# Start-up of the first tile: constants merged with the first input block into one load, opening loads and splits reordered, first matmul pair resequenced, SBUF layout adjusted

A Trainium2 kernel in raw Bass, reviewed for correctness before it was run.

## The reference

~~~python
import jax, jax.numpy as jnp
from jax import lax
import numpy as np
D_MODEL = 1024
BATCH = 1
SEQ = 2048
DEPTH = 1
DEC_BATCH = 8
DEC_SEQ = 4
PAST_LEN = 16384
PAGE_SIZE = 128
W_A = D_MODEL // 2
HGRN_EXPAND = 128
H_A = W_A // HGRN_EXPAND
DK = HGRN_EXPAND
DV = W_A // H_A
CHUNK = 32
W_B = D_MODEL // 2
POOL_WINDOWS = (2, 4, 8, 16)
N_POOL_GROUPS = len(POOL_WINDOWS)
G_B = W_B // N_POOL_GROUPS
POOL_BUF = max(POOL_WINDOWS) - 1
D_IN = 4 * W_A + 2 * W_B + 2 * D_MODEL
EPS = 1e-6
kernel_name = 'hgrn2_pool_gated_hybrid_step'
def _rmsnorm(x, g):
    x32 = x.astype(jnp.float32)
    y = x32 * lax.rsqrt(jnp.mean(x32 * x32, axis=-1, keepdims=True) + EPS)
    return (y * g.astype(jnp.float32)).astype(x.dtype)
def _hgrn2_chunked(q, k, v, logf, s0):
    B, T, H, _ = q.shape
    C = CHUNK if T >= CHUNK else T
    n = -(-T // C)
    pad = n * C - T
    def to_chunks(a):
        a = jnp.pad(a, ((0, 0), (0, pad), (0, 0), (0, 0)))
        return a.reshape(B, n, C, H, a.shape[-1]).transpose(1, 0, 3, 2, 4)
    qc, kc, vc, gc = to_chunks(q), to_chunks(k), to_chunks(v), to_chunks(logf)
    causal = jnp.tril(jnp.ones((C, C), dtype=bool))
    def step(S, blk):
        qb, kb, vb, gb = blk
        b = jnp.cumsum(gb, axis=2)
        ref = b[:, :, C // 2:C // 2 + 1]
        b_last = b[:, :, C - 1:C]
        scores = jnp.einsum('bhtd,bhsd->bhts', qb * jnp.exp(b - ref), kb * jnp.exp(ref - b))
        scores = jnp.where(causal, scores, 0.0)
        o = (jnp.einsum('bhts,bhsv->bhtv', scores, vb)
             + jnp.einsum('bhtd,bhdv->bhtv', qb * jnp.exp(b), S))
        S = (jnp.exp(b_last[:, :, 0])[..., None] * S
             + jnp.einsum('bhsd,bhsv->bhdv', kb * jnp.exp(b_last - b), vb))
        return S, o
    S, o = lax.scan(step, s0, (qc, kc, vc, gc))
    o = o.transpose(1, 0, 3, 2, 4).reshape(B, n * C, H, -1)[:, :T]
    return o, S
def _multiscale_pool(u, buf, pos0):
    B, T, _ = u.shape
    u32 = u.astype(jnp.float32)
    ext = jnp.concatenate([buf.astype(jnp.float32), u32], axis=1)
    cs = jnp.concatenate([jnp.zeros((B, 1, W_B), jnp.float32), jnp.cumsum(ext, axis=1)], axis=1)
    pos = pos0 + jnp.arange(T)
    outs = []
    for gi, w in enumerate(POOL_WINDOWS):
        lo, hi = gi * G_B, (gi + 1) * G_B
        s = cs[:, POOL_BUF + 1:POOL_BUF + 1 + T, lo:hi] - cs[:, POOL_BUF + 1 - w:POOL_BUF + 1 - w + T, lo:hi]
        cnt = jnp.minimum(pos + 1, w).astype(jnp.float32)
        outs.append(s / cnt[None, :, None])
    return jnp.concatenate(outs, axis=-1) - u32
def _layer(x, s0, buf0, pos0, lb, norm_g, w_in, hgrn_norm_g, w_proj_a, w_pool, pool_scale, w_proj_b, w_out):
    B, T, _ = x.shape
    dt = x.dtype
    h = _rmsnorm(x, norm_g)
    z = h @ w_in
    q, f, i, g_a, u, g_b, m_a, m_b = jnp.split(
        z, np.cumsum([W_A, W_A, W_A, W_A, W_B, W_B, D_MODEL]).tolist(), axis=-1)
    fgate = lb + (1.0 - lb) * jax.nn.sigmoid(f.astype(jnp.float32))
    logf = jnp.log(fgate)
    kin = 1.0 - fgate
    qf = jax.nn.silu(q.astype(jnp.float32)) * (DK ** -0.5)
    hd = lambda a: a.reshape(B, T, H_A, -1)
    o, s_new = _hgrn2_chunked(hd(qf), hd(kin), hd(i.astype(jnp.float32)), hd(logf), s0)
    o = _rmsnorm(o, hgrn_norm_g) * jax.nn.silu(hd(g_a.astype(jnp.float32)))
    y_a = o.reshape(B, T, W_A).astype(dt) @ w_proj_a
    pooled = _multiscale_pool(u, buf0, pos0).reshape(B, T, N_POOL_GROUPS, G_B)
    mixed = jnp.einsum('btgc,gcd->btgd', pooled, w_pool.astype(jnp.float32)).reshape(B, T, W_B)
    yb = mixed * pool_scale.astype(jnp.float32) * jax.nn.silu(g_b.astype(jnp.float32))
    y_b = yb.astype(dt) @ w_proj_b
    merged = jax.nn.sigmoid(m_a) * y_a + jax.nn.sigmoid(m_b) * y_b
    out = x + merged @ w_out
    new_buf = jnp.concatenate([buf0.astype(dt), u], axis=1)[:, -POOL_BUF:]
    return out, s_new, new_buf
def setup_inputs(seed: int = 0) -> dict:
    key = jax.random.key(seed)
    ks = jax.random.split(key, 14)
    nrm = lambda k, s: jax.random.normal(k, s, jnp.float32)
    return {
        'x_prompt': nrm(ks[0], (BATCH, SEQ, D_MODEL)),
        'x_sample': nrm(ks[1], (DEC_BATCH, DEC_SEQ, D_MODEL)),
        'state_hgrn': 0.5 * nrm(ks[2], (DEPTH, DEC_BATCH, H_A, DK, DV)),
        'state_pool': nrm(ks[3], (DEPTH, DEC_BATCH, POOL_BUF, W_B)),
        'norm_g': 1.0 + 0.02 * nrm(ks[4], (DEPTH, D_MODEL)),
        'w_in': nrm(ks[5], (DEPTH, D_MODEL, D_IN)) * D_MODEL ** -0.5,
        'lb_logits': 0.1 * nrm(ks[6], (DEPTH + 1, W_A)),
        'hgrn_norm_g': 1.0 + 0.02 * nrm(ks[7], (DEPTH, DV)),
        'w_proj_a': nrm(ks[8], (DEPTH, W_A, D_MODEL)) * W_A ** -0.5,
        'w_pool': nrm(ks[9], (DEPTH, N_POOL_GROUPS, G_B, G_B)) * G_B ** -0.5,
        'pool_scale': 1.0 + 0.1 * nrm(ks[10], (DEPTH, W_B)),
        'w_proj_b': nrm(ks[11], (DEPTH, W_B, D_MODEL)) * W_B ** -0.5,
        'w_out': nrm(ks[12], (DEPTH, D_MODEL, D_MODEL)) * D_MODEL ** -0.5,
        'final_norm_g': 1.0 + 0.02 * nrm(ks[13], (D_MODEL,)),
    }
def reference(x_prompt, x_sample, state_hgrn, state_pool, norm_g, w_in, lb_logits, hgrn_norm_g,
              w_proj_a, w_pool, pool_scale, w_proj_b, w_out, final_norm_g):
    lbs = jnp.cumsum(jax.nn.softmax(lb_logits.astype(jnp.float32), axis=0), axis=0)
    yp, ys = x_prompt, x_sample
    hp, pp, hs, ps = [], [], [], []
    for l in range(DEPTH):
        s0p = jnp.zeros((BATCH, H_A, DK, DV), jnp.float32)
        b0p = jnp.zeros((BATCH, POOL_BUF, W_B), x_prompt.dtype)
        yp, s_p, b_p = _layer(yp, s0p, b0p, 0, lbs[l], norm_g[l], w_in[l], hgrn_norm_g[l],
                              w_proj_a[l], w_pool[l], pool_scale[l], w_proj_b[l], w_out[l])
        ys, s_s, b_s = _layer(ys, state_hgrn[l].astype(jnp.float32), state_pool[l], PAST_LEN, lbs[l],
                              norm_g[l], w_in[l], hgrn_norm_g[l], w_proj_a[l], w_pool[l],
                              pool_scale[l], w_proj_b[l], w_out[l])
        hp.append(s_p.astype(state_hgrn.dtype)); pp.append(b_p.astype(state_pool.dtype))
        hs.append(s_s.astype(state_hgrn.dtype)); ps.append(b_s.astype(state_pool.dtype))
    y_prompt = _rmsnorm(yp, final_norm_g)
    y_sample = _rmsnorm(ys, final_norm_g)
    return (y_prompt, y_sample, jnp.stack(hp), jnp.stack(pp), jnp.stack(hs), jnp.stack(ps))
_drawn_inputs = setup_inputs
def setup_inputs(seed=0):
    import zlib
    import numpy as np
    out = dict(_drawn_inputs(seed))
    spreads = {}
    factors = {}
    for name, (base, spread) in spreads.items():
        noise = np.random.default_rng([zlib.crc32(name.encode()), seed]).standard_normal(out[name].shape)
        drawn = base * np.exp(spread * noise) if base else spread * noise
        out[name] = __import__('jax').numpy.asarray(drawn.astype(out[name].dtype))
    for name, factor in factors.items():
        out[name] = (out[name] * factor).astype(out[name].dtype)
    return out
~~~

## The kernel before

This version passed the check below.

Parts that the change does not touch are left out, as marked.

~~~python
from contextlib import ExitStack
import numpy as np
import concourse.bass as bass
from concourse import mybir
F32 = mybir.dt.float32
F32R = mybir.dt.float32r
U32 = mybir.dt.uint32
ALU = mybir.AluOpType
ACT = mybir.ActivationFunctionType
P = 128
D = 1024
KD = D // P
SEQ = 2048
NB, NT = 8, 4
SAMPLE = NB * NT
T = 416
TILES = (SEQ + SAMPLE) // T
H = 4
G = 4
CHUNK = 32
NG = 3
PT = T - SAMPLE
BUF = 15
WINDOWS = (2, 4, 8, 16)
EPS = 1e-6
QSCALE = float(P) ** -0.5
RAW = 3
RING = 4
AHEAD = RING - 1
EARLY = 4
WARM = 3
FIRST = EARLY + 2
UNITS = [(kind, h) for h in range(H) for kind in "fqig"]
UNITS += [(kind, g) for g in range(G) for kind in "ub"]
UNITS += [("ma", 0), ("mb", 0)]
for _j in range(1, KD):
    UNITS += [("ma", _j), ("mb", _j), ("y", _j - 1)]
UNITS += [("y", KD - 1)]
UNITS += [("out", _j) for _j in range(KD)]
NU = len(UNITS)
SLOT = {u: s for s, u in enumerate(UNITS)}
ACCS = []
for _kind, _i in UNITS:
    ACCS += [("ya", _i), ("yb", _i)] if _kind == "y" else [(_kind, _i)]
NA = len(ACCS)
ACC = {a: n for n, a in enumerate(ACCS)}
NZ = 4
LAST_ACC = [ACC[("yb", i)] if kind == "y" else ACC[(kind, i)] for kind, i in UNITS]
MIX_SLOT = {22: 0, 23: 1, 25: 2, 26: 3}
MEANS_SPLIT = {19 + 2 * g: g for g in range(G)}
XSQ_SLOT = {29 + k: k for k in range(KD)}
XALL, XNORM = 38, 46
H_SLOT = {47 + k: k for k in range(KD)}
SCALED = [(kind, i) for kind, i in UNITS if kind in ("f", "q", "g", "b", "ma", "mb")]
POOLED = 2
SUMMED = 4 - POOLED
B4_USES, B5_USES = [], []
for _s in range(NU):
    for _h in range(H):
# ... lines 60 to 63 left out
        if _s == 4 * _h + 9:
            B5_USES.append(("o", _h))
B5_MIDDLE = [(_use, _h) for _use, _h in B5_USES if _use == "o" or _h >= POOLED]
PLACES = [(0, 1, 2, 3), (2, 3, 0, 1), (3, 1, 2, 0)]
C_NG, C_GN, C_PS, C_FG, C_LB = 0, 8, 9, 13, 21
C_N = 29
Y_ORDER = [k for _, k in sorted([(4 * h + 13, h) for h in range(H)]
                                + [(s + 0.5, 4 + g) for s, g in MIX_SLOT.items()])]
REST_SLOT = {SLOT[("y", j)] + (2 if j == 4 else 1): j for j in range(KD)}
MASKS = 26
SMASKS = 10
ZEROED = 9
LN_EXP = "natural_log_exp_and_others"
LB_STEPS = 8
KJ = 5
DQ, DG, DR0, DR1, DK, C_FAC = 0, 4, 5, 8, 10, 14
LOWER, UPPER = slice(0, P // 2), slice(P // 2, P)
TAIL = [slice(0, T // 2), slice(T // 2, T)]
RC_FIRST = G + 1
SPLIT_SOONER = [4 * _h + 5 for _h in range(H)]
SPLIT_MEANS = 25
SPLIT_SAMPLE = [4 * _h + 7 for _h in range(H)]
OUTPUT_SLOT = (5, 6, 7, 9)
def step_kernel(nc, xT, w_all, consts, w_pool, s_in, buf_in, yT, sp_out, pp_out, ss_out, ps_out):
    with ExitStack() as ctx:
        start = (int(nc.sbuf_base) + 63) // 64 * 64
        top = [start]
        def put(name, shape, dt=F32, at=None, parts=P):
            size = 4 * int(np.prod(shape))
            if at is None:
                at = top[0]
                top[0] += (size + 31) // 32 * 32
            return nc.alloc_sbuf_tensor_at(name, [parts, *shape], dt, offset=at)
        def region(size):
            at = top[0]
            top[0] += (size + 31) // 32 * 32
            return at
        B = 4 * T
        BS = (B + 255) // 256 * 256
        def begin_at(offset):
            top[0] += (offset - top[0]) % 256
        wraw = [put(f"wraw{i}", [D]) for i in range(RAW - 1)]
        whi = [put(f"whi{i}", [D], F32R) for i in range(RING)]
        wlo = [put(f"wlo{i}", [D], F32R) for i in range(RING)]
        begin_at(64)
        h_at = region(2 * KD * BS)
        hhi = [put(f"hhi{k}", [T], F32R, h_at + k * BS) for k in range(KD)]
        hlo = [put(f"hlo{k}", [T], F32R, h_at + (KD + k) * BS) for k in range(KD)]
        pads = [h_at + k * BS + B for k in range(2 * KD)]
        def pad(name, shape):
            assert 4 * int(np.prod(shape)) <= BS - B
            return put(name, shape, F32, pads.pop())
        y_at = region(2 * KD * BS)
        yhi = [put(f"yhi{k}", [T], F32R, y_at + k * BS) for k in range(KD)]
        ylo = [put(f"ylo{k}", [T], F32R, y_at + (KD + k) * BS) for k in range(KD)]
        begin_at(160)
        r1 = region(16 * B)
        mhi = [put(f"mhi{k}", [T], F32R, r1 + k * B) for k in range(KD)]
        mlo = [put(f"mlo{k}", [T], F32R, r1 + (KD + k) * B) for k in range(KD)]
        r2 = region(KD * B)
        xin = put("xin", [KD, T], F32, r2)
        own = region(2 * B)
        hg = [r1 + i * B for i in range(16)] + [r2 + i * B for i in range(8)] + [own, own + B]
        names = ["b", "d", "dl", "e1", "e2", "e4", "e30", "e31", "q20", "q21", "ga0", "ga1", "ga2", "os",
                 "osq", "rst", "og0", "og1", "sf0", "sf1", "qf0", "qf1", "kin0", "kin1", "vt", "logf"]
        buf = {n: put("h_" + n, [T], F32, at) for n, at in zip(names, hg)}
        sf = [buf["sf0"], buf["sf1"]]
        qf = [buf["qf0"], buf["qf1"]]
        kin = [buf["kin0"], buf["kin1"]]
        ga = [buf["ga0"], buf["ga1"], buf["ga2"]]
        e3 = [buf["e30"], buf["e31"]]
        q2 = [buf["q20"], buf["q21"]]
        og = [buf["og0"], buf["og1"]]
        kt = put("kt", [T], F32, hg[names.index("logf")])
        vt, logf, bc, dd, dl = buf["vt"], buf["logf"], buf["b"], buf["d"], buf["dl"]
        e1, e2, e4 = buf["e1"], buf["e2"], buf["e4"]
        o_sb, osq, rst = buf["os"], buf["osq"], buf["rst"]
        r3 = region(10 * B + 128)
        gA = [put(f"gA{i}", [T], F32, r3 + a * B) for i, a in enumerate((0, 2, 4))]
        gB = [put(f"gB{i}", [T], F32, r3 + a * B) for i, a in enumerate((1, 3, 5))]
# ... lines 144 to 146 left out
        h0 = [put(f"h0_{k}", [T], F32, r3 + k * B) for k in range(KD)]
        bg_own = region(B)
        bg = [put("bg0", [T], F32, bg_own), put("bg1", [T], F32, r3 + 4 * B), put("bg2", [T], F32, r3 + 5 * B)]
        pa = put("pa", [BUF + T], F32, r3 + 6 * B)
# ... lines 151 to 155 left out
        yrs = put("yrs", [T], F32, r3 + 8 * B)
        xsq_at = region(2 * B)
        xsq = [put(f"xsq{i}", [T], F32, xsq_at + i * B) for i in range(2)]
        xacc_at = region(B)
        xacc = put("xacc", [T], F32, xacc_at)
        sqh_at = region(B)
        sqh = put("sqh", [T], F32R, sqh_at)
        sql = put("sql", [T], F32R, r3 + 6 * B)
        xrs = xsq[0]
        xr_at = region(KD * B)
        xres = put("xres", [KD, T], F32, xr_at)
        s0 = [put(f"s0_{i}", [NB, P], F32, at) for i, at in enumerate((r3 + 4 * 4 * P, y_at + (KD + 5) * BS))]
        snew = [put(f"snew{i}", [NB, P], F32, at) for i, at in enumerate((r3 + 4 * B, xr_at + 4 * NB * P))]
        ktm_at = region(4 * 4 * P)
        ktm = put("ktm", [4, P], F32, ktm_at)
        ks = put("ks", [P], F32R, ktm_at + 3 * 4 * P)
# ... lines 172 to 174 left out
        vtm = put("vtm", [4, P])
        wraw.append(put(f"wraw{RAW - 1}", [D]))
        vms = [put(f"vms{i}", [4, P], F32R, y_at + 4 * BS + 4 * 4 * P * i) for i in range(2)]
        xrs0 = put("xrs0", [T], F32, xr_at + (KD - 1) * B)
        wraw0 = [put(f"wraw0_{i}", [D], F32, xr_at + 4 * D * i) for i in range(EARLY - RAW)]
        kj_at = top[0]
        qr0 = put("qr0", [NG, 3, CHUNK])
        qr1 = put("qr1", [NG, 2, CHUNK])
        kj4 = put("kj4", [NG, 4, CHUNK])
        q4 = [put(f"q4_{i}", [NG, 4, CHUNK]) for i in range(2)]
        wph, wplo = put("wph", [G, P], F32R, kj_at), put("wplo", [G, P], F32R, kj_at + 4 * G * P)
        assert kj_at + 8 * G * P <= top[0]
        pooled_hi = [put(f"pooled_hi{i}", [T], F32R, hg[names.index(n)]) for i, n in enumerate(("e1", "e2"))]
        pooled_lo = [put(f"pooled_lo{i}", [T], F32R, hg[names.index(n)]) for i, n in enumerate(("e4", "e30"))]
        fac = put("fac", [NG, C_FAC])
        fset = put("fset", [NG, C_FAC])
        dec = put("dec", [NG, C_FAC])
        at_sb = put("at_sb", [T])
        ats = pad("ats", [SAMPLE])
        carry = put("carry", [H, P])
        EXT = BUF + T
        ext = put("ext", [G, EXT])
        exts_size = 4 * G * NB * (BUF + NT)
        pas_size = 4 * NB * (BUF + NT)
        exts = put("exts", [G, NB, BUF + NT], F32, xsq_at)
        pas = put("pas", [NB, BUF + NT], F32, xsq_at + exts_size)
        pbs = put("pbs", [NB, BUF + NT], F32, xsq_at + exts_size + pas_size)
        assert exts_size + 2 * pas_size <= 3 * B
        wpl = put("wpl", [G, P])
        cst = pad("cst", [C_N])
        smask = put("smask", [T])
        smask_s = pad("smask_s", [SAMPLE])
        cmask = put("cmask", [NG, P])
        cmask_s = pad("cmask_s", [NB, NT])
        bmask = pad("bmask", [NB])
        sel = [pad(f"sel{r}", [NB, NT]) for r in range(2)]
        ones = put("ones", [P], F32, sqh_at)
        ones_r = put("ones_r", [P], F32R)
        ident = put("ident", [P])
        lb = pad("lb", [8, H])
        eps_t = pad("eps_t", [1])
        rc = put("rc", [G, BUF])
        ptmp = pad("ptmp", [BUF])
        assert top[0] <= nc.sbuf_usable_end, (top[0], nc.sbuf_usable_end)
        lb0, oml, noml = lb[:, 0], lb[:, 1], lb[:, 2]
        Z = [ctx.enter_context(nc.psum_tensor(f"Z{i}", [P, 512], F32)) for i in range(NZ)]
        B4, B5, B6, B7 = [ctx.enter_context(nc.psum_tensor(f"B{i}", [P, 512], F32)) for i in range(4, 8)]
        k_mem = nc.dram_tensor("k_blocks", (T, P), F32, kind="Internal").ap()
        v_mem = nc.dram_tensor("v_blocks", (T, P), F32, kind="Internal").ap()
        def sem(name):
            return ctx.enter_context(nc.semaphore(name))
        w_landed = [sem(f"w_landed{i}") for i in range(RAW)]
        w0_landed = [sem(f"w0_landed{i}") for i in range(EARLY - RAW)]
        x0_landed = [sem(f"x0_landed{i}") for i in range(4)]
        xin_landed, xres_landed, cst_landed = sem("xin_landed"), sem("xres_landed"), sem("cst_landed")
        wpl_landed = sem("wpl_landed")
        s0_landed, buf_landed = [sem(f"s0_landed{i}") for i in range(2)], sem("buf_landed")
        y_stored, snew_stored, ends_stored = sem("y_stored"), sem("snew_stored"), sem("ends_stored")
        acc_done, tk_done, sc_done = sem("acc_done"), sem("tk_done"), sem("sc_done")
        p_done, o_done, ssq_done, mix_done = sem("p_done"), sem("o_done"), sem("ssq_done"), sem("mix_done")
        xssq_done = sem("xssq_done")
        whi_made, sq_made, sg_made, sb_made = sem("whi_made"), sem("sq_made"), sem("sg_made"), sem("sb_made")
        logf_made, exp_made, osq_made, rst_made = sem("logf_made"), sem("exp_made"), sem("osq_made"), sem("rst_made")
        xsq_made, xrs_made, hhi_made = sem("xsq_made"), sem("xrs_made"), sem("hhi_made")
        yhi_made, mhi_made, ysq_made, yrs_made = sem("yhi_made"), sem("mhi_made"), sem("ysq_made"), sem("yrs_made")
        lbe_made = sem("lbe_made")
        w_half_landed = [sem(f"w_half_landed{i}") for i in range(2)]
        whi_half_made, wlo_half_made = sem("whi_half_made"), sem("wlo_half_made")
        LEFT, RIGHT = slice(0, D // 2), slice(D // 2, D)
        wlo_made, kin_made, b_made, d_made = sem("wlo_made"), sem("kin_made"), sem("b_made"), sem("d_made")
# ... lines 245 to 292 left out
        def raw(t, n):
            return wraw0[n - RAW] if first(t) and RAW <= n < EARLY else wraw[(t * NU + n) % RAW]
        def raw_landed(engine, t, n):
            if first(t) and n < RAW:
                engine.wait_ge(w_landed[n], 16)
            elif first(t) and n < EARLY:
                engine.wait_ge(w0_landed[n - RAW], 16)
            else:
# ... lines 301 to 305 left out
        def p_value(t, last, h, i):
            return t * H + h * (3 if last else 1) + i + 1
        def k_value(t, last, h):
            return 32 * t * H + (16 if last else 32) * (h + 1)
        def win_value(t, last, g, level, sample=False):
            before = sum(range(1, g + 1)) * (2 if last else 1)
            return t * 10 + before + (2 * level + sample if last else level) + 1
        def pooled_value(t, last, g):
            return t * G + g + 1
        block = ctx.enter_context(nc.Block())
        @block.sync
        def _(sp):
            for i in range(4):
                sp.dma_start(xin[:, 2 * i:2 * i + 2, :], xT[0, :, 2 * i:2 * i + 2, :]).then_inc(x0_landed[i], 16)
                if i == 0:
                    for n in range(2):
                        sp.dma_start(wraw[n][:, LEFT], w_all[n, :, LEFT]).then_inc(w_half_landed[n], 16)
                elif i < 3:
                    sp.dma_start(wraw[i - 1][:, RIGHT], w_all[i - 1, :, RIGHT]).then_inc(w_landed[i - 1], 16)
            for n in range(2, RAW):
                sp.dma_start(wraw[n][:], w_all[n]).then_inc(w_landed[n], 16)
            for n in range(RAW, EARLY):
                sp.dma_start(wraw0[n - RAW][:], w_all[n]).then_inc(w0_landed[n - RAW], 16)
            sp.dma_start(wpl[:], w_pool).then_inc(wpl_landed, 16)
            for n in range(EARLY, FIRST):
                sp.wait_ge(wlo_made, n - RAW + 1)
                sp.dma_start(wraw[n % RAW][:], w_all[n]).then_inc(w_landed[n % RAW], 16)
            def tile(t, last):
                for s in range(NU):
                    for h in range(H):
# ... lines 336 to 342 left out
                    if first(t) and s == 9:
                        weights(t, s - 1)
                    if (s + RAW < NU or not last) and not (first(t) and (s + RAW < FIRST or s == 8)):
                        weights(t, s)
                    if s == 29 and not last:
                        sp.wait_ge(ylo_made, nth(t, 8, 7))
                        sp.dma_start(xin[:], xT[t + 1]).then_inc(xin_landed, 16)
                    if s == 13 and not first(t):
                        y_store(t - 1)
                    if s == 6 and last:
                        sp.wait_ge(yall_made, t)
                        sp.dma_start(s0[0][:], s_in[0]).then_inc(s0_landed[0], 16)
                        sp.wait_ge(acc_done, t * NA)
                        sp.dma_start(s0[1][:], s_in[1]).then_inc(s0_landed[1], 16)
                        sp.wait_ge(h32_made, (TILES - 1) * KD)
                        sp.dma_start(exts[:, :, :, 0:BUF], buf_in).then_inc(buf_landed, 16)
                    if last and s in (13, 17, 21, 25):
                        h = (s - 13) // 4
                        sp.wait_ge(s_made, s_value(t, last, h, NG + NB - 1))
                        sp.dma_start(ss_out[h], snew[min(h, 1)][:]).then_inc(snew_stored, 16)
                        if h < 2:
                            sp.wait_ge(o_done, nth(t, H, h))
                            sp.dma_start(s0[h][:], s_in[h + 2]).then_inc(s0_landed[h], 16)
                    if s == 32:
                        if last:
# ... lines 368 to 370 left out
                        ready = KD - 1 if first(t) else KD
                        sp.dma_start(xres[:, 0:ready, :], xT[t, :, 0:ready, :]).then_inc(xres_landed, 16)
                    if s == 50 and first(t):
                        sp.wait_ge(scaled, len(SCALED))
                        sp.dma_start(xres[:, KD - 1, :], xT[t, :, KD - 1, :]).then_inc(xres_landed, 16)
                if last:
                    sp.dma_start(sp_out, carry[:]).then_inc(ends_stored, 16)
                    sp.wait_ge(ybm_made, nth(t, G, G - 1))
                    sp.dma_start(pp_out, ext[:, :, PT:PT + BUF]).then_inc(ends_stored, 16)
                    sp.dma_start(ps_out, exts[:, :, :, NT:NT + BUF]).then_inc(ends_stored, 16)
                    parts = [(0, 2), (2, 4), (4, 6), (6, 7), (7, KD)]
                    for lo, hi in parts:
                        sp.wait_ge(y_made, t * KD + hi)
                        sp.dma_start(yT[t, :, lo:hi, :], xres[:, lo:hi, :]).then_inc(y_stored, 16)
                    sp.wait_ge(ends_stored, 48)
                    sp.wait_ge(snew_stored, 16 * H)
                    sp.wait_ge(y_stored, 16 * (TILES - 1 + len(parts)))
            def weights(t, s):
                n = s + RAW
                sp.wait_ge(wlo_made, nth(t, NU, s))
                r = (t * NU + n) % RAW
                sp.dma_start(wraw[r][:], w_all[n % NU]).then_inc(w_landed[r], 16)
            def values_out(t, h):
                n = t * H + h
# ... lines 395 to 426 left out
            def y_store(t):
                sp.wait_ge(y_made, nth(t, KD, KD - 1))
                sp.dma_start(yT[t], xres[:]).then_inc(y_stored, 16)
            tile(0, False)
            for t in range(1, TILES - 1):
# ... lines 432 to 434 left out
        def _(pe):
# ... lines 436 to 537 left out
            def outputs(t, last, h):
# ... lines 539 to 562 left out
                mm.then_inc(o_done, 1)
            def product(t, s, acc, blocks):
                opened(t, acc)
                out = Z[ACC[acc] % NZ][:, 0:T]
# ... lines 567 to 577 left out
            def tile(t, last):
                for s, (kind, i) in enumerate(UNITS):
# ... lines 580 to 582 left out
                    if first(t) and s < 3:
                        if s == 0:
                            first_pair()
                        elif s == 2:
                            late_low(s)
                        continue
                    pe.wait_ge(wlo_made, nth(t, NU, s))
                    if kind == "y":
# ... lines 591 to 593 left out
                        product(t, s, ("yb", i), [(k, yhi[k], ylo[k], *ready(k)) for k in range(4, 8)])
                    elif kind == "out" and i < 2:
                        if i == 0:
                            pe.wait_ge(wlo_made, nth(t, NU, s + 1))
# ... lines 598 to 604 left out
                            for u in range(2):
                                part(s + u, Z[ACC[("out", u)] % NZ][:, 0:T], KD - 1, mhi[KD - 1], mlo[KD - 1], False,
                                     True).then_inc(acc_done, 1)
                    elif kind == "out":
                        product(t, s, (kind, i), [(k, mhi[k], mlo[k], None, None) for k in range(KD)])
                    else:
# ... lines 611 to 615 left out
            def first_pair():
                def high(u, k):
                    pe.wait_ge(whi_half_made if k < KD // 2 else whi_made, u + 1)
                    pe.wait_ge(hhi_made, k + 1)
                    pe.matmul(Z[u][:, 0:T], whi[u][:, k * P:(k + 1) * P], hhi[k][:], start=(k == 0), stop=False)
                def low_input(u, k):
                    pe.wait_ge(hlo_made, k + 1)
                    pe.matmul(Z[u][:, 0:T], whi[u][:, k * P:(k + 1) * P], hlo[k][:], start=False, stop=False)
                def low_weights(u, k):
                    pe.wait_ge(wlo_half_made if k < KD // 2 else wlo_made, u + 1)
                    return pe.matmul(Z[u][:, 0:T], wlo[u][:, k * P:(k + 1) * P], hhi[k][:], start=False,
                                     stop=(k == KD - 1))
                for k in range(0, KD, 2):
                    if k == 2:
                        for i in (k, k + 1):
                            for u in range(2):
                                high(u, i)
                                low_weights(u, i)
                            for u in range(2):
                                low_input(u, i)
                        continue
                    for u in range(2):
                        for i in (k, k + 1):
                            high(u, i)
                            low_input(u, i)
                        for i in (k, k + 1):
                            mm = low_weights(u, i)
                        if k == KD - 2:
                            mm.then_inc(acc_done, 1)
            def late_low(u):
                out = Z[u][:, 0:T]
                pe.wait_ge(whi_made, u + 1)
                for k in range(KD):
                    if k == 7:
                        x_squares()
# ... lines 651 to 660 left out
            pe.wait_ge(zeroed, ZEROED)
            for _ in range(WARM):
                pe.matmul(B5[:, 0:PT], ones_r[:].bitcast(F32), at_sb[:, 0:PT], start=True, stop=True)
            tile(0, False)
# ... lines 665 to 668 left out
        def _(act):
# ... lines 670 to 672 left out
            def x_square(t, k):
                if k == 0:
                    act.wait_ge(xin_landed, 16 * t + 16)
                if k >= 3:
                    act.wait_ge(xacc_made, nth(t, KD - 1, k - 3))
                act.activation(xacc[:] if k == 0 else xsq[k % 2][:], xin[:, k, :],
                               ACT.Square).then_inc(xsq_made, 1)
            def first_norm():
# ... lines 681 to 868 left out
                        ins = act.activation(yrs[:, c], yrs[:, c], ACT.Exp, scale=-0.5)
                    ins.then_inc(yrs_made, 1)
            def y_norm(t):
                act.wait_ge(yall_made, t + 1)
                act.activation(yrs[:], yrs[:], ACT.Ln, bias=eps_t[:], scale=1.0 / D).then_inc(yln_made, 1)
                act.wait_ge(yln_made, t + 1)
                act.activation(yrs[:], yrs[:], ACT.Exp, scale=-0.5).then_inc(yrs_made, 1)
            def y_square(t, j):
                act.wait_ge(z_sem("out", j), z_done(t, "out", j))
                if j >= 3:
                    act.wait_ge(yacc_made, nth(t, KD - 1, j - 3))
                act.activation(yacc[:] if j == 0 else ysq[j % 2][:], xres[:, j, :], ACT.Square).then_inc(ysq_made, 1)
            act.dma_start(cst[:], consts).then_inc(cst_landed, 16)
            act.preload_act_table_set(LN_EXP)
            act.wait_ge(zeroed, ZEROED)
            act.wait_ge(cst_landed, 16)
            def weighted_hi(k):
                act.wait_ge(x0_landed[k // 2], 16)
                act.activation(hhi[k][:], xin[:, k, :], ACT.Copy,
                               scale=cst[:, C_NG + k:C_NG + k + 1]).then_inc(hhi_made, 1)
            def square(k):
                act.activation(h0[k][:], xin[:, k, :], ACT.Square).then_inc(xsq_made, 1)
            def split_half(n, c, landed, made):
                act.wait_ge(landed[n], 16)
                act.activation(whi[n][:, c], wraw[n][:, c], ACT.Copy).then_inc(made, 1)
            weighted_hi(0)
            weighted_hi(1)
            split_half(0, LEFT, w_half_landed, whi_half_made)
            split_half(1, LEFT, w_half_landed, whi_half_made)
            square(0)
            weighted_hi(2)
            weighted_hi(3)
            split_half(0, RIGHT, w_landed, whi_made)
            weighted_hi(4)
            weighted_hi(5)
            split_half(1, RIGHT, w_landed, whi_made)
            weighted_hi(6)
            weighted_hi(7)
            square(1)
            split(0, 2)
            for k in range(2, KD):
                square(k)
            act.wait_ge(lb_made, 3)
            act.activation(lb[:, 3:5], lb[:, 3:5], ACT.Exp).then_inc(lbe_made, 1)
            split(0, 3)
            act.wait_ge(acc_done, 1)
# ... lines 915 to 922 left out
        def _(dve):
# ... lines 924 to 943 left out
            def h_block(value, k):
# ... lines 945 to 948 left out
                if k < KD:
                    dve.scalar_tensor_tensor(out=h32[k % 2][:], in0=xin[:, k, :],
                                             scalar=cst[:, C_NG + k:C_NG + k + 1], in1=xrs[:], op0=ALU.mult,
                                             op1=ALU.mult).then_inc(h32_made, 1)
                if k:
# ... lines 954 to 1101 left out
            def residual(t, j):
                if j == 0:
                    dve.wait_ge(xres_landed, 16 * t + 32)
                dve.wait_ge(acc_done, acc_ready(t, "out", j))
                dve.tensor_tensor(xres[:, j, :], z_bank("out", j)[:, 0:T], xres[:, j, :],
                                  ALU.add).then_inc(z_sem("out", j), 1)
            def tile(t, last):
                for s in range(NU):
# ... lines 1110 to 1217 left out
                    for g in range(G):
                        if s == 18 + 2 * g:
                            gated(t, "b", g, bg[g % 3], sb_made, cst[:, C_PS + g:C_PS + g + 1])
                        if s == 18 + 2 * g:
                            means(t, last, g)
# ... lines 1223 to 1265 left out
            def split_squares(src, made, value):
                dve.tensor_copy(sqh[:], src[:]).then_inc(made[0], 1)
                dve.wait_ge(made[0], value)
                dve.tensor_tensor(sql[:], src[:], sqh[:].bitcast(F32), ALU.subtract).then_inc(made[1], 1)
            def output(t, blocks):
                dve.wait_ge(yrs_made, t + 1)
                for j in blocks:
                    dve.scalar_tensor_tensor(out=xres[:, j, :], in0=xres[:, j, :],
                                             scalar=cst[:, C_FG + j:C_FG + j + 1], in1=yrs[:], op0=ALU.mult,
                                             op1=ALU.mult).then_inc(y_made, 1)
            zero = [ext[:, :, 0:BUF], carry[:], at_sb[:], ats[:], fac[:], ktm[:, 3, :], vtm[:, 3, :]]
            for z in zero:
                dve.memset(z, 0.0).then_inc(zeroed, 1)
            dve.memset(eps_t[:], EPS).then_inc(zeroed, 1)
            dve.wait_ge(masks, 1)
            dve.tensor_copy(ones_r[:], ones[:]).then_inc(zeroed, 1)
            l0, l1 = cst[:, C_LB:C_LB + H], cst[:, C_LB + H:C_LB + 2 * H]
            dve.wait_ge(cst_landed, 16)
            dve.tensor_tensor(lb[:, 5], l0, l1, ALU.max).then_inc(lb_made, 1)
            dve.wait_ge(lb_made, 1)
            dve.tensor_tensor(lb[:, 3], l0, lb[:, 5], ALU.subtract).then_inc(lb_made, 1)
            dve.tensor_tensor(lb[:, 4], l1, lb[:, 5], ALU.subtract).then_inc(lb_made, 1)
            def weighted_lo(k):
                dve.wait_ge(hhi_made, k + 1)
                dve.scalar_tensor_tensor(out=hlo[k][:], in0=xin[:, k, :], scalar=cst[:, C_NG + k:C_NG + k + 1],
                                         in1=hhi[k][:].bitcast(F32), op0=ALU.mult,
                                         op1=ALU.subtract).then_inc(hlo_made, 1)
            def scale(kind, i):
                if kind in ("y", "out"):
                    return
                z = z_bank(kind, i)[:, 0:T]
                dve.wait_ge(acc_done, acc_ready(0, kind, i))
                if kind == "i":
                    dve.tensor_tensor(z, z, xrs0[:], ALU.mult).then_inc(v_scaled, 1)
                    dve.wait_ge(v_scaled, i + 1)
                    values(0, i)
                elif kind == "u":
                    dve.tensor_tensor(ext[:, i, BUF:EXT], z, xrs0[:], ALU.mult).then_inc(z_sem(kind, i), 1)
                else:
# ... lines 1305 to 1313 left out
                dve.tensor_scalar(lb[:, 1], lb[:, 0], -1.0, 1.0, ALU.mult, ALU.add).then_inc(lb_made, 1)
                dve.wait_ge(lb_made, 7)
                dve.tensor_scalar(lb[:, 2], lb[:, 1], -1.0, None, ALU.mult).then_inc(lb_made, 1)
            def counts():
                for g in range(G):
                    dve.tensor_scalar(rc[:, g, :], rc[:, g, :], float(WINDOWS[g]), None, ALU.min).then_inc(rc_used, 1)
                dve.wait_ge(rc_used, G)
                dve.reciprocal(rc[:], rc[:]).then_inc(rc_used, 1)
            def split_half(n, c, hi_made, made):
                dve.wait_ge(hi_made, n + 1)
                dve.tensor_tensor(wlo[n][:, c], wraw[n][:, c], whi[n][:, c].bitcast(F32), ALU.subtract).then_inc(made, 1)
            weighted_lo(0)
            weighted_lo(1)
            split_half(0, LEFT, whi_half_made, wlo_half_made)
            split_half(1, LEFT, whi_half_made, wlo_half_made)
            weighted_lo(2)
            weighted_lo(3)
            split_half(0, RIGHT, whi_made, wlo_made)
            weighted_lo(4)
            weighted_lo(5)
            split_half(1, RIGHT, whi_made, wlo_made)
            weighted_lo(6)
            weighted_lo(7)
            for k in range(2, KD):
                dve.wait_ge(xsq_made, k + 1)
                if k > 3:
# ... lines 1340 to 1354 left out
        def _(pool):
# ... lines 1356 to 1430 left out
            for at in (DQ, DR0, DR1, DK):
                step(pool.memset(fset[:, :, at:at + 1], 1.0))
            step(pool.memset(smask[:].rearrange("p (c n) -> p c n", n=CHUNK)[:, :, 0:1], 0.0))
            step(pool.memset(smask_s[:].rearrange("p (c n) -> p c n", n=NT)[:, :, 0:1], 0.0))
# ... lines 1435 to 1448 left out
            step(pool.iota(rc[:], pattern=[[0, G], [1, BUF]], base=1, channel_multiplier=0,
                           allow_small_or_imprecise_dtypes=True))
            assert count[0] == MASKS
            count[0] = 0
            def sample_step(ins):
# ... lines 1454 to 1463 left out
            for r in range(2):
                sample_step(pool.memset(sel[r][:], 0.0))
                sample_step(pool.affine_select(out=sel[r][:], in_=sel[r][:], compare_op=ALU.not_equal, fill=1.0,
                                               base=r * P, pattern=[[-9 * NT, NB], [-1, NT]], channel_multiplier=1))
            assert count[0] == SMASKS
            tile(0, False)
            for t in range(1, TILES - 1):
# ... lines 1471 to 1475 left out
def kernel(x_prompt, x_sample, state_hgrn, state_pool, norm_g, w_in, lb_logits, hgrn_norm_g, w_proj_a, w_pool,
           pool_scale, w_proj_b, w_out, final_norm_g):
    import concourse.bacc as bacc
    from concourse.bass_utils import run_bass_kernel_spmd
    a = [np.asarray(v) for v in (x_prompt, x_sample, state_hgrn, state_pool, norm_g, w_in, lb_logits, hgrn_norm_g,
                                 w_proj_a, w_pool, pool_scale, w_proj_b, w_out, final_norm_g)]
    (xp, xs, sh, spl, ng, win, lbl, hn, wa, wp, psc, wb, wo, fg) = a
    win, wa, wb, wo = win[0], wa[0], wb[0], wo[0]
    x = np.concatenate([xp.reshape(SEQ, D), xs.reshape(SAMPLE, D)]).reshape(TILES, T, KD, P).transpose(0, 3, 2, 1)
    width = D // 2
    first = {"q": 0, "f": width, "i": 2 * width, "g": 3 * width, "u": 4 * width, "b": 5 * width,
             "ma": 6 * width, "mb": 6 * width + D}
    blocks = []
    for kind, i in UNITS:
        if kind == "y":
            blocks.append(np.concatenate([column_block(wa, i * P), column_block(wb, i * P)], axis=1))
        elif kind == "out":
            blocks.append(column_block(wo, i * P))
        else:
            blocks.append(column_block(win, first[kind] + i * P))
    consts = np.concatenate([ng.reshape(KD, P).T, hn.reshape(1, P).T, psc.reshape(G, P).T, fg.reshape(KD, P).T,
                             lbl.reshape(2, H, P).transpose(2, 0, 1).reshape(P, 2 * H)], axis=1)
    arrays = {
        "xT": x, "w_all": np.stack(blocks), "consts": consts, "w_pool": wp[0].transpose(1, 0, 2),
        "s_in": sh[0].transpose(1, 2, 0, 3), "buf_in": spl[0].reshape(NB, BUF, G, P).transpose(3, 2, 0, 1),
    }
    arrays = {n: np.ascontiguousarray(v) for n, v in arrays.items()}
    outs = {"yT": x.shape, "sp_out": (P, H, P), "pp_out": (P, G, BUF), "ss_out": (H, P, NB, P),
            "ps_out": (P, G, NB, BUF)}
    nc = bacc.Bacc("TRN2", target_bir_lowering=False, num_devices=1)
    args = [nc.dram_tensor(n, v.shape, mybir.dt.from_np(v.dtype), kind="ExternalInput").ap()
            for n, v in arrays.items()]
    args += [nc.dram_tensor(n, v, F32, kind="ExternalOutput").ap() for n, v in outs.items()]
    step_kernel(nc, *args)
    r = run_bass_kernel_spmd(nc, [arrays], core_ids=[0]).results[0]
    y = np.asarray(r["yT"]).transpose(0, 3, 2, 1).reshape(SEQ + SAMPLE, D)
    return (
        np.ascontiguousarray(y[:SEQ]).reshape(1, SEQ, D),
        np.ascontiguousarray(y[SEQ:]).reshape(NB, NT, D),
        np.ascontiguousarray(np.asarray(r["sp_out"]).transpose(1, 0, 2)).reshape(1, 1, H, P, P),
        np.ascontiguousarray(np.asarray(r["pp_out"]).transpose(2, 1, 0)).reshape(1, 1, BUF, G * P),
        np.ascontiguousarray(np.asarray(r["ss_out"]).transpose(2, 0, 1, 3)).reshape(1, NB, H, P, P),
        np.ascontiguousarray(np.asarray(r["ps_out"]).transpose(2, 3, 1, 0)).reshape(1, NB, BUF, G * P),
    )
~~~

## The change

The change shortens the time to the first useful matmul. The constants and block 0 of the first input tile now arrive in one SP transfer, into an `xfirst` tensor that covers `cst`, placed directly in front of `xin`, and block 0 of `xin`, while the left halves of the first two weight blocks are issued from the ACT queue. ACT, DVE and PE work in the order in which data lands: block 0, then the left half of weight 0, then block 1. One warm-up matmul is dropped, and `fset` moves into an alignment gap to pay for the new space.

~~~diff
--- before.py
+++ after.py
@@ -27,9 +27,9 @@
 RAW = 3
 RING = 4
 AHEAD = RING - 1
 EARLY = 4
-WARM = 3
+WARM = 2
 FIRST = EARLY + 2
 UNITS = [(kind, h) for h in range(H) for kind in "fqig"]
 UNITS += [(kind, g) for g in range(G) for kind in "ub"]
 UNITS += [("ma", 0), ("mb", 0)]
@@ -83,9 +83,9 @@
 SPLIT_SOONER = [4 * _h + 5 for _h in range(H)]
 SPLIT_MEANS = 25
 SPLIT_SAMPLE = [4 * _h + 7 for _h in range(H)]
 OUTPUT_SLOT = (5, 6, 7, 9)
-def step_kernel(nc, xT, w_all, consts, w_pool, s_in, buf_in, yT, sp_out, pp_out, ss_out, ps_out):
+def step_kernel(nc, xT, w_all, x_first, w_pool, s_in, buf_in, yT, sp_out, pp_out, ss_out, ps_out):
     with ExitStack() as ctx:
         start = (int(nc.sbuf_base) + 63) // 64 * 64
         top = [start]
         def put(name, shape, dt=F32, at=None, parts=P):
@@ -104,8 +104,9 @@
             top[0] += (offset - top[0]) % 256
         wraw = [put(f"wraw{i}", [D]) for i in range(RAW - 1)]
         whi = [put(f"whi{i}", [D], F32R) for i in range(RING)]
         wlo = [put(f"wlo{i}", [D], F32R) for i in range(RING)]
+        fset = put("fset", [NG, C_FAC])
         begin_at(64)
         h_at = region(2 * KD * BS)
         hhi = [put(f"hhi{k}", [T], F32R, h_at + k * BS) for k in range(KD)]
         hlo = [put(f"hlo{k}", [T], F32R, h_at + (KD + k) * BS) for k in range(KD)]
@@ -119,10 +120,14 @@
         begin_at(160)
         r1 = region(16 * B)
         mhi = [put(f"mhi{k}", [T], F32R, r1 + k * B) for k in range(KD)]
         mlo = [put(f"mlo{k}", [T], F32R, r1 + (KD + k) * B) for k in range(KD)]
+        xc_at = region(256) + 128
         r2 = region(KD * B)
+        assert xc_at + 128 == r2
         xin = put("xin", [KD, T], F32, r2)
+        cst = put("cst", [32], F32, xc_at)
+        xfirst = put("xfirst", [32 + T], F32, xc_at)
         own = region(2 * B)
         hg = [r1 + i * B for i in range(16)] + [r2 + i * B for i in range(8)] + [own, own + B]
         names = ["b", "d", "dl", "e1", "e2", "e4", "e30", "e31", "q20", "q21", "ga0", "ga1", "ga2", "os",
                  "osq", "rst", "og0", "og1", "sf0", "sf1", "qf0", "qf1", "kin0", "kin1", "vt", "logf"]
@@ -186,9 +191,8 @@
         assert kj_at + 8 * G * P <= top[0]
         pooled_hi = [put(f"pooled_hi{i}", [T], F32R, hg[names.index(n)]) for i, n in enumerate(("e1", "e2"))]
         pooled_lo = [put(f"pooled_lo{i}", [T], F32R, hg[names.index(n)]) for i, n in enumerate(("e4", "e30"))]
         fac = put("fac", [NG, C_FAC])
-        fset = put("fset", [NG, C_FAC])
         dec = put("dec", [NG, C_FAC])
         at_sb = put("at_sb", [T])
         ats = pad("ats", [SAMPLE])
         carry = put("carry", [H, P])
@@ -200,9 +204,8 @@
         pas = put("pas", [NB, BUF + NT], F32, xsq_at + exts_size)
         pbs = put("pbs", [NB, BUF + NT], F32, xsq_at + exts_size + pas_size)
         assert exts_size + 2 * pas_size <= 3 * B
         wpl = put("wpl", [G, P])
-        cst = pad("cst", [C_N])
         smask = put("smask", [T])
         smask_s = pad("smask_s", [SAMPLE])
         cmask = put("cmask", [NG, P])
         cmask_s = pad("cmask_s", [NB, NT])
@@ -225,9 +228,9 @@
             return ctx.enter_context(nc.semaphore(name))
         w_landed = [sem(f"w_landed{i}") for i in range(RAW)]
         w0_landed = [sem(f"w0_landed{i}") for i in range(EARLY - RAW)]
         x0_landed = [sem(f"x0_landed{i}") for i in range(4)]
-        xin_landed, xres_landed, cst_landed = sem("xin_landed"), sem("xres_landed"), sem("cst_landed")
+        xin_landed, xres_landed, xfirst_landed = sem("xin_landed"), sem("xres_landed"), sem("xfirst_landed")
         wpl_landed = sem("wpl_landed")
         s0_landed, buf_landed = [sem(f"s0_landed{i}") for i in range(2)], sem("buf_landed")
         y_stored, snew_stored, ends_stored = sem("y_stored"), sem("snew_stored"), sem("ends_stored")
         acc_done, tk_done, sc_done = sem("acc_done"), sem("tk_done"), sem("sc_done")
@@ -314,14 +317,13 @@
             return t * G + g + 1
         block = ctx.enter_context(nc.Block())
         @block.sync
         def _(sp):
-            for i in range(4):
+            sp.dma_start(xfirst[:], x_first).then_inc(xfirst_landed, 16)
+            sp.dma_start(xin[:, 1, :], xT[0, :, 1, :]).then_inc(x0_landed[0], 16)
+            for i in range(1, 4):
                 sp.dma_start(xin[:, 2 * i:2 * i + 2, :], xT[0, :, 2 * i:2 * i + 2, :]).then_inc(x0_landed[i], 16)
-                if i == 0:
-                    for n in range(2):
-                        sp.dma_start(wraw[n][:, LEFT], w_all[n, :, LEFT]).then_inc(w_half_landed[n], 16)
-                elif i < 3:
+                if i < 3:
                     sp.dma_start(wraw[i - 1][:, RIGHT], w_all[i - 1, :, RIGHT]).then_inc(w_landed[i - 1], 16)
             for n in range(2, RAW):
                 sp.dma_start(wraw[n][:], w_all[n]).then_inc(w_landed[n], 16)
             for n in range(RAW, EARLY):
@@ -634,8 +636,21 @@
                             for u in range(2):
                                 low_input(u, i)
                         continue
                     for u in range(2):
+                        if k == 0:
+                            for i in (k, k + 1):
+                                high(u, i)
+                                if i == 0 or u:
+                                    low_input(u, i)
+                                if u == 0:
+                                    low_weights(u, i)
+                            if u == 0:
+                                low_input(u, k + 1)
+                            else:
+                                for i in (k, k + 1):
+                                    low_weights(u, i)
+                            continue
                         for i in (k, k + 1):
                             high(u, i)
                             low_input(u, i)
                         for i in (k, k + 1):
@@ -877,29 +892,31 @@
                 act.wait_ge(z_sem("out", j), z_done(t, "out", j))
                 if j >= 3:
                     act.wait_ge(yacc_made, nth(t, KD - 1, j - 3))
                 act.activation(yacc[:] if j == 0 else ysq[j % 2][:], xres[:, j, :], ACT.Square).then_inc(ysq_made, 1)
-            act.dma_start(cst[:], consts).then_inc(cst_landed, 16)
+            for n in range(2):
+                act.dma_start(wraw[n][:, LEFT], w_all[n, :, LEFT]).then_inc(w_half_landed[n], 16)
             act.preload_act_table_set(LN_EXP)
             act.wait_ge(zeroed, ZEROED)
-            act.wait_ge(cst_landed, 16)
+            act.wait_ge(xfirst_landed, 16)
             def weighted_hi(k):
-                act.wait_ge(x0_landed[k // 2], 16)
+                if k:
+                    act.wait_ge(x0_landed[k // 2], 16)
                 act.activation(hhi[k][:], xin[:, k, :], ACT.Copy,
                                scale=cst[:, C_NG + k:C_NG + k + 1]).then_inc(hhi_made, 1)
             def square(k):
                 act.activation(h0[k][:], xin[:, k, :], ACT.Square).then_inc(xsq_made, 1)
             def split_half(n, c, landed, made):
                 act.wait_ge(landed[n], 16)
                 act.activation(whi[n][:, c], wraw[n][:, c], ACT.Copy).then_inc(made, 1)
             weighted_hi(0)
+            split_half(0, LEFT, w_half_landed, whi_half_made)
             weighted_hi(1)
-            split_half(0, LEFT, w_half_landed, whi_half_made)
             split_half(1, LEFT, w_half_landed, whi_half_made)
-            square(0)
             weighted_hi(2)
             weighted_hi(3)
             split_half(0, RIGHT, w_landed, whi_made)
+            square(0)
             weighted_hi(4)
             weighted_hi(5)
             split_half(1, RIGHT, w_landed, whi_made)
             weighted_hi(6)
@@ -1279,9 +1296,9 @@
             dve.memset(eps_t[:], EPS).then_inc(zeroed, 1)
             dve.wait_ge(masks, 1)
             dve.tensor_copy(ones_r[:], ones[:]).then_inc(zeroed, 1)
             l0, l1 = cst[:, C_LB:C_LB + H], cst[:, C_LB + H:C_LB + 2 * H]
-            dve.wait_ge(cst_landed, 16)
+            dve.wait_ge(xfirst_landed, 16)
             dve.tensor_tensor(lb[:, 5], l0, l1, ALU.max).then_inc(lb_made, 1)
             dve.wait_ge(lb_made, 1)
             dve.tensor_tensor(lb[:, 3], l0, lb[:, 5], ALU.subtract).then_inc(lb_made, 1)
             dve.tensor_tensor(lb[:, 4], l1, lb[:, 5], ALU.subtract).then_inc(lb_made, 1)
@@ -1322,10 +1339,10 @@
             def split_half(n, c, hi_made, made):
                 dve.wait_ge(hi_made, n + 1)
                 dve.tensor_tensor(wlo[n][:, c], wraw[n][:, c], whi[n][:, c].bitcast(F32), ALU.subtract).then_inc(made, 1)
             weighted_lo(0)
+            split_half(0, LEFT, whi_half_made, wlo_half_made)
             weighted_lo(1)
-            split_half(0, LEFT, whi_half_made, wlo_half_made)
             split_half(1, LEFT, whi_half_made, wlo_half_made)
             weighted_lo(2)
             weighted_lo(3)
             split_half(0, RIGHT, whi_made, wlo_made)
@@ -1495,9 +1512,10 @@
             blocks.append(column_block(win, first[kind] + i * P))
     consts = np.concatenate([ng.reshape(KD, P).T, hn.reshape(1, P).T, psc.reshape(G, P).T, fg.reshape(KD, P).T,
                              lbl.reshape(2, H, P).transpose(2, 0, 1).reshape(P, 2 * H)], axis=1)
     arrays = {
-        "xT": x, "w_all": np.stack(blocks), "consts": consts, "w_pool": wp[0].transpose(1, 0, 2),
+        "xT": x, "w_all": np.stack(blocks),
+        "x_first": np.concatenate([consts, np.zeros((P, 32 - C_N), consts.dtype), x[0, :, 0]], axis=1), "w_pool": wp[0].transpose(1, 0, 2),
         "s_in": sh[0].transpose(1, 2, 0, 3), "buf_in": spl[0].reshape(NB, BUF, G, P).transpose(3, 2, 0, 1),
     }
     arrays = {n: np.ascontiguousarray(v) for n, v in arrays.items()}
     outs = {"yT": x.shape, "sp_out": (P, H, P), "pp_out": (P, G, BUF), "ss_out": (H, P, NB, P),
~~~

## The check

The check is the build for the chip, then a run in the instruction-level simulator with its race detector on. The run must end, and the outputs must be finite and agree with the reference within bounds. The ways it can end:

A. it passes
B. a data race: two accesses to the same memory (SBUF, PSUM or DRAM) that nothing orders, a PSUM bank conflict among them
C. a semaphore race: a wait that different increments can meet, or an increment or clear that is not ordered with a wait and can change what the wait sees
D. deadlock or hang: instructions wait on each other for ever, whether the build finds the cycle, the simulator stops, or the run times out
E. NaN or inf turns up in an output or on the way
F. wrong values: finite, but they differ from the reference by more than the check allows
G. a read of memory that was never written or still holds another tile's data, or an access out of bounds
H. the build refuses the kernel: no space, an operand or instruction that the hardware rules do not allow, or a check of the builder such as low-precision accumulation
I. the chip stops the program with an error

## The review, before the run

**SBUF layout and space.** `B` is 4·416 = 1664 and `BS` is 1792. `region(256)` sits between `r1` and `r2`. `xc_at` is 128 bytes below `r2`, and the assert states this.
- `cst` is 32 floats, exactly 128 bytes. `xfirst` is 448 floats, so it covers `cst` plus `xin[:, 0, :]` and ends at `r2 + B`, where `xin[:, 1, :]` begins.
- `mlo[7]` ends 128 bytes below `xc_at`. The `hg` slots start at `r1` and `r2`, so none covers `cst`.
- Later `xin` reloads start at `r2`, so the constants survive every tile.
- `r2` keeps its residue mod 256, and `own` still follows `r2`.

Space is tight. Summing the visible `put` and `region` sizes gives about 212,416 bytes, plus the start offset, 96 for `begin_at(160)`, the gap before `h_at` and the new 256. The Trainium skill's SBUF page leaves about 208 KiB, or 212,992 bytes.
- With a base of 128 mod 256, `fset` (192 bytes) exactly fills the gap that `begin_at(64)` used to waste. Net growth is 64 and the total is about 212,896.
- A base of 0 or 64 gives the same total. Only 192 mod 256 would overflow.
- The move of `fset` makes sense for 128: without it the total would be 213,088 and would not fit. Hidden allocations remain a small risk.

**First input and constants.** One SP DMA writes `xfirst`.
- ACT waits `act.wait_ge(xfirst_landed, 16)` before `weighted_hi(0)`, which needs both `cst` and `xin[:, 0, :]`.
- DVE waits on the same semaphore before reading `l0, l1`. `weighted_lo(0)` also waits for `hhi_made`.
- Block 1 has its own DMA on `x0_landed[0]`, and `if k:` keeps that wait for k = 1. Blocks 2 to 7 are unchanged.
- Each landing semaphore here carries one DMA and is waited at its full 16.

**Weight halves.** The left halves are now issued from ACT into `wraw[0]` and `wraw[1]`; SP still writes the right halves, which are disjoint bytes.
- ACT waits `w_half_landed[n]` before splitting, and DVE waits `whi_half_made`.
- SP reuses `wraw[1]` only after `wlo_made` reaches 2, which follows both halves' splits on DVE. The change of queue therefore opens no unordered write.

**Reordered splits.** `hhi_made`, `hlo_made`, `whi_half_made`, `wlo_half_made`, `whi_made` and `xsq_made` each count the same events in the same relative order. `square(0)` moves later but still precedes `square(1)`, and the visible DVE waits use `xsq_made` counts.

**First matmul pair.** For k = 0, u = 0 issues high 0, low_input 0, low_weights 0, high 1, low_weights 1, low_input 1. For u = 1 it issues two high/low_input pairs, then two low_weights.
- That is six products per accumulator, as before, with none missing or repeated.
- `start` is set only on the first write to each `Z[u]`, so the bank's bits are cleared once.
- The inner `continue` skips only k = 0. The `acc_done` increments at k = 6 stay.
- The waits for `whi` and `hhi` sit in `high`, which still comes first for each `u` and block; `low_input` waits for `hlo` and `low_weights` for `wlo`. The new order changes only fp32 summation order.

**Deadlock.** PE needs `hhi` 1, `whi_half` 1, `hlo` 1, `wlo_half` 1, `hhi` 2, `hlo` 2, then the second half-weight. ACT and DVE produce them in that order, and neither waits on PE during this stretch. The DMAs at the head of SP and ACT have no waits.

**Warm-up.** `WARM` of 2 still writes `B5[:, 0:PT]` and carries no semaphore.

**Host side.** `x_first` is (128, 29 + 3 + 416) = (128, 448). `x[0, :, 0]` is (P, T) because `x` is (TILES, P, KD, T). Dictionary order matches the new parameter order. The padding columns are zero and unread.

**Pads.** Removing `cst` from the pads shifts later pad tensors by one slot. All slots are 128 bytes and disjoint from `hhi`/`hlo`.

**Least trust:** the SBUF total, then any unseen line that still names `cst_landed` or treats `x0_landed[0]` as covering block 0. The visible users were all converted.

Chances: A 89%, B 3%, C 1%, D 1%, E 0.5%, F 1%, G 1%, H 3%, I 0.5%.

Forecast: A.

## The result

The version read memory that it had not written, or went out of bounds.

~~~text
RuntimeError: Attempt to read data for sbuf tensor cst_109 (id: 66) accessed memory that's potentially conflicting with
  - xfirst_110 (line 96, 
~~~

## The repair

A later version passed the same check. Against the failing version:

~~~diff
--- before.py
+++ after.py
@@ -118,21 +118,20 @@
         yhi = [put(f"yhi{k}", [T], F32R, y_at + k * BS) for k in range(KD)]
         ylo = [put(f"ylo{k}", [T], F32R, y_at + (KD + k) * BS) for k in range(KD)]
         begin_at(160)
         r1 = region(16 * B)
         mhi = [put(f"mhi{k}", [T], F32R, r1 + k * B) for k in range(KD)]
         mlo = [put(f"mlo{k}", [T], F32R, r1 + (KD + k) * B) for k in range(KD)]
         xc_at = region(256) + 128
         r2 = region(KD * B)
         assert xc_at + 128 == r2
-        xin = put("xin", [KD, T], F32, r2)
-        cst = put("cst", [32], F32, xc_at)
-        xfirst = put("xfirst", [32 + T], F32, xc_at)
+        xcst = put("xcst", [32 + KD * T], F32, xc_at)
+        cst, xin = xcst[:, 0:32], xcst[:, 32:].rearrange("p (k t) -> p k t", t=T)
         own = region(2 * B)
         hg = [r1 + i * B for i in range(16)] + [r2 + i * B for i in range(8)] + [own, own + B]
         names = ["b", "d", "dl", "e1", "e2", "e4", "e30", "e31", "q20", "q21", "ga0", "ga1", "ga2", "os",
                  "osq", "rst", "og0", "og1", "sf0", "sf1", "qf0", "qf1", "kin0", "kin1", "vt", "logf"]
         buf = {n: put("h_" + n, [T], F32, at) for n, at in zip(names, hg)}
         sf = [buf["sf0"], buf["sf1"]]
         qf = [buf["qf0"], buf["qf1"]]
         kin = [buf["kin0"], buf["kin1"]]
         ga = [buf["ga0"], buf["ga1"], buf["ga2"]]
@@ -312,19 +311,19 @@
             return 32 * t * H + (16 if last else 32) * (h + 1)
         def win_value(t, last, g, level, sample=False):
             before = sum(range(1, g + 1)) * (2 if last else 1)
             return t * 10 + before + (2 * level + sample if last else level) + 1
         def pooled_value(t, last, g):
             return t * G + g + 1
         block = ctx.enter_context(nc.Block())
         @block.sync
         def _(sp):
-            sp.dma_start(xfirst[:], x_first).then_inc(xfirst_landed, 16)
+            sp.dma_start(xcst[:, 0:32 + T], x_first).then_inc(xfirst_landed, 16)
             sp.dma_start(xin[:, 1, :], xT[0, :, 1, :]).then_inc(x0_landed[0], 16)
             for i in range(1, 4):
                 sp.dma_start(xin[:, 2 * i:2 * i + 2, :], xT[0, :, 2 * i:2 * i + 2, :]).then_inc(x0_landed[i], 16)
                 if i < 3:
                     sp.dma_start(wraw[i - 1][:, RIGHT], w_all[i - 1, :, RIGHT]).then_inc(w_landed[i - 1], 16)
             for n in range(2, RAW):
                 sp.dma_start(wraw[n][:], w_all[n]).then_inc(w_landed[n], 16)
             for n in range(RAW, EARLY):
                 sp.dma_start(wraw0[n - RAW][:], w_all[n]).then_inc(w0_landed[n - RAW], 16)
~~~

## Why

**The fault.** Two names were given to the same bytes, and data written under one name is read under the other.

The failing version allocates three tensors over one stretch of SBUF:
- `cst = put("cst", [32], F32, xc_at)` covers 128 bytes from `xc_at`.
- `xfirst = put("xfirst", [32 + T], F32, xc_at)` covers 4·(32 + 416) = 1792 bytes from the same `xc_at`.
- `xin = put("xin", [KD, T], F32, r2)` starts at `r2 = xc_at + 128`, so its block 0 (1664 bytes) is the rest of `xfirst`.

The only transfer that fills those bytes for the first tile is `sp.dma_start(xfirst[:], x_first)`. The change removed `act.dma_start(cst[:], consts)`, and no line shown writes through `cst` any more. The load that covered `xin[:, 0, :]` was replaced as well: SP now writes only blocks 1 to 7 of the first tile through `xin`.

**Order of events.** The DMA lands and raises `xfirst_landed`. ACT and DVE each wait for it with `wait_ge(xfirst_landed, 16)`.

A read of `cst` then follows. On ACT it is the `scale=cst[:, C_NG + k:C_NG + k + 1]` of `weighted_hi(0)`. On DVE it is `dve.tensor_tensor(lb[:, 5], l0, l1, ALU.max)`. The bytes last came in as `xfirst`, so the simulator refuses a read of them as `cst`.

The message fits this: a read for "sbuf tensor cst_109" touches memory "potentially conflicting with" "xfirst_110". Its "line 96" counts out to the `return nc.alloc_sbuf_tensor_at(...)` inside `put`, the place where the other tensor was allocated. It is not the line of the read.

By the code, the values were in place and ordered; what was missing was a write under the name being read. The input `xin[:, k, :]` with k = 0 in `weighted_hi(0)` has the same defect. It would probably have been refused next if only `cst` had been mended (not run).

**The repair.** Three edits work together:
- `xcst = put("xcst", [32 + KD * T], F32, xc_at)` makes one allocation of 128 + 13,312 bytes, exactly the old span.
- `cst, xin = xcst[:, 0:32], xcst[:, 32:].rearrange(...)` turns both names into views of it.
- The DMA writes `xcst[:, 0:32 + T]`, so writer and readers are the same tensor.

No address, byte count, wait or order changes. The repair tells the simulator what the author's layout already meant. By the waits shown it silences nothing real, because the transfer was already awaited.

The repaired version keeps the lower `WARM`, the moved `fset`, the ACT-issued weight halves, the reordered splits and the new order of the first matmul pair. It passes, so none of these had to change.

**What the evidence does not settle.** The message is cut off. It does not show which engine's read of `cst` was caught first, or whether more tensors were listed.

## On a chip

Probably no harm on a chip, though no chip run is shown. By the code, the three names are fixed offsets into the same bytes, and ACT and DVE wait for the full `xfirst_landed` increment before reading. The Trainium skill's SBUF page describes an operand as a start address plus steps and counts, with no tensor name in it, so the objection shown is the simulator's.

## The review in hindsight

The review saw the overlap and closed it as geometry. It wrote that `xfirst` "covers `cst` plus `xin[:, 0, :]`", and then that ACT waits on `xfirst_landed` "before `weighted_hi(0)`, which needs both `cst` and `xin[:, 0, :]`". From there it assumed that correct bytes at a correct address, properly awaited, are enough. It never asked under which tensor's name they had been written, and gave G 1%.

A search by name would have shown it. With `act.dma_start(cst[:], consts)` gone, `cst` is read on ACT and DVE and is the destination of nothing shown. Block 0 of `xin` has no first-tile write under its own name either.

An older overlay in the kernel differs visibly. `wraw0` and `xres` share `xr_at`, but each is filled by its own `sp.dma_start` before use.

The named weak spots, the SBUF total and leftover uses of `cst_landed`, were not the fault. The checks of the waits, the matmul order and the host array were sound: those parts stand unchanged in the version that passes.

## What to carry to other kernels

When a change merges loads by laying one tensor over several others, list for each name who writes it and who reads it, by tensor name as well as by address. The simulator can refuse a read through one allocation of bytes last written through another, even when a semaphore orders the two. Allocate one tensor over the whole span and make the smaller names slices or views of it.
